# A change to a kernel

A Trainium2 kernel in raw Bass for eight cores. Each change is traced through the code before it is run; then its result is given, and at the end why.

## The inputs

From the reference program:

~~~python
D_MODEL = 2048
BATCH = 4
SEQ = 4096
DEPTH = 1
HEAD_DIM = 128
N_Q_HEADS = 8
N_KV_HEADS = 2
GQA_GROUP = N_Q_HEADS // N_KV_HEADS
ATTN_WIDTH = N_Q_HEADS * HEAD_DIM
KV_WIDTH = N_KV_HEADS * HEAD_DIM
CONV_WIDTH = D_MODEL - ATTN_WIDTH
CONV_GROUPS = 8
MIX_WIDTH = ATTN_WIDTH + CONV_WIDTH
CONV_K = 3
GRID_W = 64
Q_BLOCK = 128
ROPE_THETA = 10000.0
ROPE_AXIS_DIM = HEAD_DIM // 2
EPS = 1e-6
SPLIT_SIZES = (ATTN_WIDTH, KV_WIDTH, KV_WIDTH, ATTN_WIDTH,
               CONV_WIDTH, CONV_WIDTH, CONV_WIDTH, CONV_WIDTH)
IN_PROJ_WIDTH = sum(SPLIT_SIZES)
kernel_name = "hymba_gqa_axialrope_shortconv_block"
def setup_inputs(seed: int = 0) -> dict:
    key = jax.random.key(seed)
    ks = jax.random.split(key, 10)
    f32 = jnp.float32
    x = jax.random.normal(ks[0], (BATCH, SEQ, D_MODEL), f32)
    norm_in = 1.0 + 0.02 * jax.random.normal(ks[1], (DEPTH, D_MODEL), f32)
    w_in = jax.random.normal(ks[2], (DEPTH, D_MODEL, IN_PROJ_WIDTH), f32) * D_MODEL ** -0.5
    q_norm = 1.0 + 0.02 * jax.random.normal(ks[3], (DEPTH, HEAD_DIM), f32)
    k_norm = 1.0 + 0.02 * jax.random.normal(ks[4], (DEPTH, HEAD_DIM), f32)
    conv_w = jax.random.normal(ks[5], (DEPTH, CONV_K, CONV_WIDTH), f32) * CONV_K ** -0.5
    conv_b = 0.02 * jax.random.normal(ks[6], (DEPTH, CONV_WIDTH), f32)
    w_out = jax.random.normal(ks[7], (DEPTH, MIX_WIDTH, D_MODEL), f32) * MIX_WIDTH ** -0.5
    norm_final = 1.0 + 0.02 * jax.random.normal(ks[8], (D_MODEL,), f32)
    return {"x": x, "norm_in": norm_in, "w_in": w_in, "q_norm": q_norm, "k_norm": k_norm,
            "conv_w": conv_w, "conv_b": conv_b, "w_out": w_out, "norm_final": norm_final}
~~~

## The kernel

This version passes the check below. Parts that the changes do not touch are left out, as marked.

~~~python
import contextlib
import numpy as np
import concourse.bass as bass
import concourse.mybir as mybir
from concourse.bass_utils import run_bass_kernel_spmd
F32 = mybir.dt.float32
BF16 = mybir.dt.bfloat16
AF = mybir.ActivationFunctionType
ALU = mybir.AluOpType
AX = mybir.AxisListType
D = 2048
S = 4096
NB = 4
NCORES = 8
NQH = 8
KC = 16
OWN = 2048
NOT = OWN // 128
NKT = S // 128
NFR = NKT + 1
HALO = 0
NPAIR = NKT // 2
NQB = 4
NBLK = NQH * NQB
NST = 16
NSTEP = NBLK * NST
EPS = 1e-6
OFF_Q, OFF_K, OFF_V, OFF_GA, OFF_CB, OFF_CC, OFF_CX, OFF_GC = 0, 1024, 1280, 1536, 2560, 3584, 4608, 5632
SQ128 = float(np.sqrt(128.0))
CC, CX, CB, GC = 0, 1, 2, 3
def last_front(p):
    return 2 * p + 2
N1 = 32
CONV = [(CC, 0), (CX, 0), (CC, 1), (CX, 1), (CB, 0), (GC, 0), (CC, 2), (CX, 2), (CB, 1), (GC, 1),
        (CC, 3), (CX, 3), (CB, 2), (GC, 2), (CB, 3), (GC, 3)]
CONV += [(4 * j + kind, b) for j in range(1, 7) for kind in (CC, CX, CB, GC) for b in range(4)]
CONV += [(28 + kind, b) for kind in (CC, CX) for b in range(4)]
CONV += [(30, 0), (30, 1), (31, 0), (30, 2), (31, 1), (30, 3), (31, 2), (31, 3)]
CONV_AT = {slot: n for n, slot in enumerate(CONV)}
NCONV = len(CONV)
S1_COUNT = {4: 1, 5: 1, 17: 2, 18: 2, 19: 2}
S1_COUNT.update({f: 1 for f in list(range(8, 17)) + list(range(20, NFR))})
S1_FIRST = {f: sum(S1_COUNT.get(i, 0) for i in range(f)) for f in range(-1, NFR)}
S1_HALO = {5: 0, 23: 1}
def s1_slots(f):
    return range(S1_FIRST[f], S1_FIRST[f] + S1_COUNT.get(f, 0))
def w_home(wi):
    return wi % 4 if wi < 8 else wi % 2
def w_load_no(wi):
    return wi // 4 + 1 if wi < 8 else 3 + (wi - 8) // 2
def w_prev(wi):
    return wi - 4 if wi < 10 else wi - 2
NSLOT = [4] * 4 + [3] * 26 + [2, 0]
SLOT0 = [N1 + sum(NSLOT[:k]) for k in range(NBLK + 1)]
NSEG = [NSLOT[k] + (2 if k + 1 < NBLK else 0) for k in range(NBLK)]
SEG0 = [sum(NSEG[:k]) for k in range(NBLK + 1)]
def fill_upto(k, s):
    n = NSEG[k] * 8
    return 0 if s == 0 or n == 0 else 4 + (n - 4) * (s - 1) // (NST - 1)
def after_seg(k, seg):
    return [s for s in range(NST + 1) if fill_upto(k, s) >= 8 * (seg + 1)][0] if seg < NSEG[k] else NST
def seg_bank(k, seg):
    return 6 + (SEG0[k] + seg) % 2
def slot_block(n):
    return [k for k in range(NBLK) if SLOT0[k] <= n < SLOT0[k + 1]][0]
def conv_bank(n):
    if n < N1:
        return 6 + n % 2
    k = slot_block(n)
    i = n - SLOT0[k]
    return seg_bank(k, 1 if i == 0 else i + 2)
HALO_IN = {}
for _n in range(N1, NCONV):
    _k, _wi = slot_block(_n), CONV[_n][0]
    if _n - SLOT0[_k] == 2 and _wi % 4 in (CC, CX) and _wi not in HALO_IN.values():
        HALO_IN[_k] = _wi
def count_before(n, kind):
    return len([1 for wi, b in CONV[:n] if wi % 4 == kind])
def build_program():
    nc = bass.Bass("TRN2", target_bir_lowering=False)
    def din(name, shape, dt=F32):
        return nc.dram_tensor(name, list(shape), dt, kind="ExternalInput").ap()
    x_own = din("x_own", [OWN, D])
    x_oth = din("x_oth", [OWN, D])
    x_halo = din("x_halo", [2, D])
    wkv_d = din("wkv", [4, 128, 2048])
# ... lines 87 to 99 left out
    y = nc.dram_tensor("y", [OWN, D], F32, kind="ExternalOutput").ap()
    def sb(name, shape, dt=F32):
        return nc.alloc_sbuf_tensor(name, list(shape), dt)
    KT = sb("KT", [128, 2, S], BF16)
    V1 = sb("V1", [128, 2, NKT, 130], BF16)
    HN = sb("HN", [128, NQB, KC, 512], BF16)
    HH = sb("HH", [128, KC, 2], BF16)
    MIX = sb("MIX", [128, KC, OWN], BF16)
    PG = sb("PG", [128, 4, 1024], BF16)
    GT = sb("GT", [128, 2, 512], F32)
    OGQ = sb("OGQ", [128, 2, 512], BF16)
    QT0 = sb("QT0", [128, 512], BF16)
    WQA = sb("WQA", [128, 2, 2048], BF16)
    WR = sb("WR", [128, 2, 2048], BF16)
    U = sb("U", [128, OWN + 2], F32)
    QN = sb("QN", [128, 512], F32)
    RA = sb("RA", [128, 2, 256], F32)
    QB = sb("QB", [128, 4, 128], BF16)
    TAB = sb("TAB", [128, 4, 2, 64], F32)
    GQ = sb("GQ", [128, 128], F32)
    JNK = sb("JNK", [128, 2, 128], BF16)
    IDENT = sb("IDENT", [128, 128], BF16)
    SMALL = sb("SMALL", [128, 62], F32)
    PS = nc.alloc_psum_tensor("PS", [128, 8, 512], F32)
    RSC, RS4 = SMALL[:, 0:4], SMALL[:, 4:12]
    RL = SMALL[:, 12:20]
    NEGB, SM, MHALF = SMALL[:, 20:21], SMALL[:, 21:24], SMALL[:, 24:28]
    UHC = SMALL[:, 28:30]
    CONVW, CONVB = SMALL[:, 30:54], SMALL[:, 54:62]
    def flat_f32(view):
        return view.rearrange("p a b -> p (a b)").bitcast(F32)
    XS01 = flat_f32(MIX[:, 0:4, :])
    XS = [XS01[:, 0:2048], XS01[:, 2048:4096], flat_f32(WQA[:, :, :])]
    XH = flat_f32(PG[:, :, :])
    HNB = [MIX[:, 4, :], MIX[:, 5, :]]
    SQJ = MIX[:, 9, :]
    GB = flat_f32(MIX[:, 10:12, :])
    WKV = MIX[:, 12:16, :].rearrange("p a b -> p (a b)").rearrange("p (k c) -> p k c", k=KC)
    HNO = [PG[:, 2 * i:2 * i + 2, :].rearrange("p a b -> p (a b)").rearrange("p (k c) -> p k c", k=KC)
           for i in range(2)]
    QT = [QT0[:, :], OGQ[:, 1, :]]
    OG = OGQ[:, 0, :].rearrange("p (t d) -> p t d", t=4)
    TABK = [OGQ[:, i, :].bitcast(F32).rearrange("p (t c f) -> p t c f", t=2, c=2) for i in range(2)]
    GK = QT0[:, 0:256].bitcast(F32)
    PT = [PG[:, i, :].rearrange("p (a b) -> p a b", a=2) for i in range(3)]
    GATE = [GT[:, 0, :], PG[:, 3, :].bitcast(F32)]
    TC = GT[:, 1, :]
    WQ = WQA[:, 0, :].rearrange("p (k c) -> p k c", k=KC)
    WGA = WQA[:, 1, :].rearrange("p (k c) -> p k c", k=KC)
    WCF = [WR[:, 0, :], WR[:, 1, :], MIX[:, 6, :], MIX[:, 7, :]]
    WC = [w.rearrange("p (k c) -> p k c", k=KC) for w in WCF]
    V0 = V1[:, 0, :, :].rearrange("p a b -> p (a b)")
    WOUT = [KT[:, 0, 0:D], KT[:, 0, D:2 * D], V0[:, 0:D], V0[:, D:2 * D]]
# ... lines 153 to 155 left out
    GFIN = U[:, 0:2048]
    XO = [flat_f32(WR[:, :, :]), flat_f32(WQA[:, :, :]), flat_f32(PG[:, :, :])]
    OSJ = GT[:, :, :].rearrange("p a b -> p (a b)").bitcast(BF16)
    def x_src(f):
        if f == HALO:
            return x_halo[:, :], 2
        if f <= NOT:
            return x_own[(f - 1) * 128:f * 128, :], 128
        t = f - 1 - NOT
        return x_oth[t * 128:(t + 1) * 128, :], 128
    def x_buf(f):
        return XH if f == HALO else XS[(f - 1) % 3]
    def wait_x(eng, f):
        if f == HALO:
            eng.wait_ge(d_xh, 16)
        else:
            eng.wait_ge(d_x[(f - 1) % 3], 16 * ((f - 1) // 3 + 1))
    def rows(f):
        return 2 if f == HALO else 128
    def hn_dst(f, k0):
        if f == HALO:
            return HH[:, k0:k0 + 8, :]
        if f <= NOT:
            o = f - 1
            return HN[:, o // 4, k0:k0 + 8, (o % 4) * 128:(o % 4 + 1) * 128]
        return HNO[f % 2][:, k0:k0 + 8, :]
    def kv_banks(p):
        return 2 * (p % 2)
    with contextlib.ExitStack() as es:
        def sem(name):
            return es.enter_context(nc.semaphore(name))
# ... lines 187 to 193 left out
        d_tabq = sem("d_tabq")
        d_wc = [sem("d_wc%d" % i) for i in range(4)]
        d_wq = sem("d_wq")
        d_wga = sem("d_wga")
# ... lines 198 to 214 left out
        a_sq = sem("act_front_sq")
        a_ht = sem("act_hn")
        a_ssq = sem("act_qk_sq")
        a_v = sem("act_v")
# ... lines 219 to 240 left out
        v_mc = sem("dve_mix_c")
# ... lines 242 to 250 left out
        def wait_conv_read(eng, n):
            wi, b = CONV[n]
            j, kind = divmod(wi, 4)
            eng.wait_ge(conv_read[kind], 4 * j + b + 1)
        def wait_halo_read(eng, wi):
            eng.wait_ge(a_uh if wi % 4 == CC else v_halo, wi // 4 + 1)
        def wait_conv_done(eng, n):
            wi, b = CONV[n]
            j, kind = divmod(wi, 4)
            eng.wait_ge(s_conv[kind], 4 * j + b + 1)
        block = es.enter_context(nc.Block())
        @block.sync
        def _(sp):
            def load_x(f):
                src, n = x_src(f)
                if f >= 4:
                    sp.wait_ge(v_hn, f - 2)
                done = d_xh if f == HALO else d_x[(f - 1) % 3]
                sp.dma_start(out=x_buf(f)[0:n, :], in_=src).then_inc(done, 16)
            def load_tabk(p):
                if p >= 2:
                    sp.wait_ge(v_qb, p - 1)
                sp.dma_start(out=TABK[p % 2], in_=tabk_d[p]).then_inc(d_tabk[p % 2], 16)
            def load_tabq(k):
                qb = k % NQB
                if k > 0:
                    sp.wait_ge(v_qb, NPAIR + k)
                sp.dma_start(out=TAB[:, :, :, :], in_=tabq_d[qb]).then_inc(d_tabq, 16)
            def load_xo(t):
                if t >= 3:
                    sp.wait_ge(d_y[t % 3], 16 * (t // 3))
                sp.dma_start(out=XO[t % 3], in_=x_own[t * 128:(t + 1) * 128, :]).then_inc(d_xo[t % 3], 16)
# ... lines 283 to 289 left out
            for f in range(4, NFR):
# ... lines 291 to 293 left out
                if f == 6:
                    load_tabk(1)
                if f >= 10 and f % 2 == 0:
                    load_tabk((f - 6) // 2)
            load_tabk(NPAIR - 2)
            load_tabk(NPAIR - 1)
            load_tabq(0)
            for k in range(1, NBLK):
                load_tabq(k)
            sp.wait_ge(s_ga, NBLK)
            load_xo(1)
            sp.wait_ge(s_conv[GC], 32)
            load_xo(0)
            sp.wait_ge(v_mc, 32)
            sp.dma_start(out=GFIN, in_=gfin_d).then_inc(d_gfin, 16)
            sp.wait_ge(v_og, NBLK)
            load_xo(2)
            for t in range(NOT - 1):
# ... lines 312 to 320 left out
            for i in range(3):
                sp.wait_ge(d_y[i], 16 * (len(range(i, t, 3)) + (4 if i == t % 3 else 0)))
        @block.tensor
        def _(pe):
            def front_transposes(f):
                n = rows(f)
                pe.wait_ge(v_hn, f + 1)
                if f > 0:
                    pe.wait_ge(a_ht, f)
                    pe.wait_ge(v_ht, f)
                for kc in range(KC):
                    psb = PS[:, 4 + kc // 8, :].bitcast(BF16)
                    ins = pe.transpose(out=psb[:, (kc % 8) * 128:(kc % 8) * 128 + n],
                                       in_=HNB[f % 2][0:n, kc * 128:(kc + 1) * 128], identity=IDENT[0:n, 0:n])
                ins.then_inc(s_tr, 1)
            def kv_project(f):
                t = f - 1
                p = t // 2
                bank = kv_banks(p) + t % 2
                pe.wait_ge(a_ht, f + 1)
                pe.wait_ge(v_ht, f + 1)
                if t % 2 == 0 and p >= 2:
                    pe.wait_ge(v_qn, p - 1)
                    pe.wait_ge(a_v, p - 1)
                for kc in range(KC):
                    if t == 0 and kc % 4 == 0:
                        pe.wait_ge(d_wkv[kc // 4], 16)
                    if t < NOT:
                        lhsT = HN[:, t // 4, kc, (t % 4) * 128:(t % 4 + 1) * 128]
                    else:
                        lhsT = HNO[f % 2][:, kc, :]
                    ins = pe.matmul(out=PS[:, bank, :], lhsT=lhsT, rhs=WKV[:, kc, :],
                                    start=(kc == 0), stop=(kc == KC - 1))
                ins.then_inc(s_kv, 1)
            def k_transposes(p, bank):
                pe.wait_ge(v_qb, p + 1)
                psb = PS[:, bank, :].bitcast(BF16)
                for i in range(4):
                    ins = pe.transpose(out=psb[:, i * 128:(i + 1) * 128], in_=QB[:, i, :], identity=IDENT[:, :])
                ins.then_inc(s_kt, 1)
            def q_transposes(k, bank):
                pe.wait_ge(v_qb, NPAIR + k + 1)
                psb = PS[:, bank, :].bitcast(BF16)
                for i in range(4):
                    ins = pe.transpose(out=psb[:, i * 128:(i + 1) * 128], in_=QB[:, i, :], identity=IDENT[:, :])
                ins.then_inc(s_qt, 1)
            def o_transposes(k, bank):
                pe.wait_ge(v_og, k + 1)
                psb = PS[:, bank, :].bitcast(BF16)
                for i in range(4):
                    ins = pe.transpose(out=psb[:, i * 128:(i + 1) * 128], in_=OG[:, i, :], identity=IDENT[:, :])
                ins.then_inc(s_ot, 1)
            def token_major(w, k, bank, half):
                tt, kh = divmod(half, 2)
                for kc in range(kh * 8, kh * 8 + 8):
                    ins = pe.matmul(out=PS[:, bank, tt * 128:(tt + 1) * 128],
                                    lhsT=HN[:, k % NQB, kc, tt * 128:(tt + 1) * 128], rhs=w[:, kc, :],
                                    start=(kc == 0), stop=(kc == KC - 1))
                return ins
            def q_project(k, bank, half):
                if half == 0:
                    pe.wait_ge(d_wq, 16 * (k // NQB + 1))
                ins = token_major(WQ, k, bank, half)
                if half == 7:
                    ins.then_inc(s_q, 1)
            def gate_project(k, bank, half):
                if half == 0:
                    pe.wait_ge(d_wga, 16 * (k // NQB + 1))
                ins = token_major(WGA, k, bank, half)
                if half == 7:
                    ins.then_inc(s_ga, 1)
            def conv_project(n, kcs):
                wi, b = CONV[n]
                kind = wi % 4
                if kcs[0] == 0:
                    pe.wait_ge(d_wc[w_home(wi)], 16 * w_load_no(wi))
                for kc in kcs:
                    ins = pe.matmul(out=PS[:, conv_bank(n), :], lhsT=WC[w_home(wi)][:, kc, :], rhs=HN[:, b, kc, :],
                                    start=(kc == 0), stop=(kc == KC - 1))
                if kcs[-1] == KC - 1:
                    ins.then_inc(s_conv[kind], 1)
            def conv_halo(wi, bank, col):
                for kc in range(KC):
                    ins = pe.matmul(out=PS[:, bank, col:col + 2], lhsT=WC[w_home(wi)][:, kc, :],
                                    rhs=HH[:, kc, :], start=(kc == 0), stop=(kc == KC - 1))
                ins.then_inc(s_hcc if wi % 4 == CC else s_hcx, 1)
            def scores(e):
                k, s = divmod(e, NST)
                h = k // NQB
                if s == 0:
                    pe.wait_ge(v_qt, k + 1)
                if e >= 2:
                    pe.wait_ge(a_ex, e - 1)
                for i in range(2):
                    kt = 2 * s + i
                    ins = pe.matmul(out=PS[:, 2 * (e % 2) + i, :], lhsT=KT[:, h // 4, kt * 128:(kt + 1) * 128],
                                    rhs=QT[k % 2], start=True, stop=True)
                ins.then_inc(s_qk, 1)
            def values(e):
                k, s = divmod(e, NST)
                h = k // NQB
                pe.wait_ge(a_ex, e + 1)
                if s == 0 and k > 0:
                    pe.wait_ge(v_og, k)
                for i in range(2):
                    kt = 2 * s + i
                    for qt in range(4):
                        ins = pe.matmul(out=PS[:, 4 + qt // 2, (qt % 2) * 256:(qt % 2) * 256 + 129],
                                        lhsT=PT[e % 3][:, i, qt * 128:(qt + 1) * 128], rhs=V1[:, h // 4, kt, 0:129],
                                        start=(kt == 0 and qt % 2 == 0), stop=(kt == NKT - 1), skip_group_check=True)
                ins.then_inc(s_pv, 1)
            def fill(k, seg, half):
                n0 = SLOT0[k]
                bank, other = seg_bank(k, seg), seg_bank(k, seg + 1)
                if seg == 0:
                    if half == 0:
                        wait_conv_read(pe, n0 - 2)
                        if k - 1 in HALO_IN and NSLOT[k - 1] == 3:
                            wait_halo_read(pe, HALO_IN[k - 1])
                    if half == 6 and k > 0:
                        wait_conv_read(pe, n0 - 1)
                        o_transposes(k - 1, other)
                    q_project(k + 1, bank, half)
                elif seg == 1:
                    if half == 0:
                        if k > 0:
                            pe.wait_ge(v_ma, k)
                        else:
                            wait_conv_read(pe, n0 - 1)
                    conv_project(n0, range(2 * half, 2 * half + 2))
                elif seg == 2:
                    if half == 0:
                        pe.wait_ge(v_qn, NPAIR + k + 2)
                    gate_project(k + 1, bank, half)
                elif seg == 3:
                    if half == 0:
                        wait_conv_read(pe, n0)
                    if half == 4:
                        pe.wait_ge(v_gate, k + 2)
                        q_transposes(k + 1, other)
                    conv_project(n0 + 1, range(2 * half, 2 * half + 2))
                elif seg == 4:
                    if half == 0:
                        pe.wait_ge(v_qt, k + 2)
                    if half == 4 and k in HALO_IN:
                        wait_conv_read(pe, n0 + 1)
                        conv_halo(HALO_IN[k], other, 0)
                    conv_project(n0 + 2, range(2 * half, 2 * half + 2))
                else:
                    if half == 0:
                        wait_conv_read(pe, n0 + 1)
                        if k in HALO_IN:
                            wait_halo_read(pe, HALO_IN[k])
                    conv_project(n0 + 3, range(2 * half, 2 * half + 2))
            pe.wait_ge(d_id, 16)
            front_transposes(0)
            for f in range(NFR):
                if f + 1 < NFR:
                    if f - 1 in S1_HALO:
                        pe.wait_ge(v_halo, S1_HALO[f - 1] + 1)
                    if f >= 6 and f % 2 == 0:
                        pe.wait_ge(a_kt, (f - 6) // 2 + 1)
                    front_transposes(f + 1)
                if f > 0:
                    kv_project(f)
                if f >= 5 and f % 2 == 1:
                    pe.wait_ge(v_ht, min(f + 2, NFR))
                    k_transposes((f - 5) // 2, 5)
                for n in s1_slots(f):
                    if n >= 2:
                        wait_conv_read(pe, n - 2)
                    conv_project(n, range(KC))
                if f in S1_HALO:
                    pe.wait_ge(a_ht, f + 2)
                    conv_halo(4 * S1_HALO[f] + CC, 4, 0)
                    conv_halo(4 * S1_HALO[f] + CX, 4, 2)
            for half in range(8):
                q_project(0, 4, half)
            pe.wait_ge(a_kt, NPAIR - 2)
            k_transposes(NPAIR - 2, 5)
            wait_conv_read(pe, N1 - 4)
            conv_project(N1 - 2, range(KC))
            pe.wait_ge(v_qn, NPAIR - 1)
            pe.wait_ge(a_v, NPAIR - 1)
            for half in range(8):
                gate_project(0, 1, half)
            pe.wait_ge(a_kt, NPAIR - 1)
            k_transposes(NPAIR - 1, 5)
            wait_conv_read(pe, N1 - 3)
            conv_project(N1 - 1, range(KC))
            pe.wait_ge(v_qn, NPAIR + 1)
            q_transposes(0, 4)
            pe.wait_ge(v_gate, 1)
            scores(0)
            for k in range(NBLK):
                for s in range(NST):
                    e = k * NST + s
                    if e == 0:
                        pe.wait_ge(v_qn, NPAIR)
                        pe.wait_ge(a_v, NPAIR)
                    if e + 1 < NSTEP:
                        scores(e + 1)
                    for hq in range(fill_upto(k, s), fill_upto(k, s + 1)):
                        fill(k, *divmod(hq, 8))
                    if k == NBLK - 1 and s == 2:
                        wait_conv_read(pe, NCONV - 2)
                        o_transposes(k - 1, seg_bank(k, 0))
                    values(e)
            for t in range(NOT):
                if t == 0:
                    pe.wait_ge(a_ex, NSTEP)
                    pe.wait_ge(v_mc, 32)
                elif t == 1:
                    pe.wait_ge(v_og, NBLK)
                    pe.wait_ge(v_ma, NBLK)
                else:
                    pe.wait_ge(v_oa, t - 1)
                pe.wait_ge(v_ma, NBLK - NQB + t // 4 + 1)
                for db in range(4):
                    for ec in range(KC):
                        if t == 0 and db == 0 and ec % 4 == 0:
                            pe.wait_ge(d_wo[ec // 4], 64)
                        ins = pe.matmul(out=PS[:, 4 * (t % 2) + db, :], lhsT=MIX[:, ec, t * 128:(t + 1) * 128],
                                        rhs=WOUT[ec][:, db * 512:(db + 1) * 512],
                                        start=(ec == 0), stop=(ec == KC - 1))
                    if t == NOT - 1 and db < 3:
                        ins.then_inc(s_op, 1)
                    if t == 0 and db == 1:
                        pe.wait_ge(v_ma, NBLK - 1)
                        o_transposes(NBLK - 1, 7)
                ins.then_inc(s_op, 1)
        @block.scalar
        def _(act):
            def front_square(f):
                n = rows(f)
                wait_x(act, f)
                if f > 0:
                    act.wait_ge(a_sq, f)
                if f >= 4:
                    act.wait_ge(v_hn, f - 3)
                act.activation(out=SQJ[0:n, :], in_=x_buf(f)[0:n, :], func=AF.Square,
                               accum_out=RSC[0:n, f % 4:f % 4 + 1]).then_inc(a_sq, 1)
            def front_copy(f):
                n = rows(f)
                act.wait_ge(s_tr, f + 1)
                src = PS[:, 4, :].bitcast(BF16).rearrange("p (a b) -> p a b", a=8)[:, :, 0:n]
                act.copy(out=hn_dst(f, 0), in_=src).then_inc(a_ht, 1)
            def row_squares(n, src):
                for i in range(4):
                    c = 4 * n + i
                    if c >= 2:
                        act.wait_ge(a_ssq, c - 1)
                    if i == 0 and n >= 2:
                        act.wait_ge(v_qn, n - 1)
                    col = (n % 2) * 4 + i
                    act.activation(out=JNK[:, c % 2, :], in_=src(i), func=AF.Square,
                                   accum_out=RS4[:, col:col + 1]).then_inc(a_ssq, 1)
            def k_squares(p):
                b = kv_banks(p)
                act.wait_ge(s_kv, 2 * p + 2)
                row_squares(p, lambda i: PS[:, b + i % 2, (i // 2) * 128:(i // 2 + 1) * 128])
            def q_squares(k, bank):
                act.wait_ge(s_q, k + 1)
                row_squares(NPAIR + k, lambda i: PS[:, bank, i * 128:(i + 1) * 128])
            def v_copy(p):
                b = kv_banks(p)
                act.wait_ge(s_kv, 2 * p + 2)
                src = PS[:, b:b + 2, 256:512].rearrange("p t (h d) -> p h t d", h=2)
                act.copy(out=V1[:, :, 2 * p:2 * p + 2, 0:128], in_=src).then_inc(a_v, 1)
            def kt_copy(p, bank):
                act.wait_ge(s_kt, p + 1)
                src = PS[:, bank, :].bitcast(BF16)[:, 0:512].rearrange("p (h c) -> p h c", h=2)
                act.copy(out=KT[:, :, p * 256:(p + 1) * 256], in_=src).then_inc(a_kt, 1)
            def conv_evict(n):
                wi, b = CONV[n]
                j, kind = divmod(wi, 4)
                bank = conv_bank(n)
                if kind == CC:
                    act.wait_ge(s_conv[CC], 4 * j + b + 1)
                    if j > 0:
                        act.wait_ge(v_mc, 4 * (j - 1) + min(b + 2, 4))
                    act.copy(out=U[:, 1 + b * 512:1 + (b + 1) * 512], in_=PS[:, bank, :]).then_inc(a_cc, 1)
                elif kind == GC:
                    act.wait_ge(s_conv[GC], 4 * j + b + 1)
                    act.wait_ge(v_cb, count_before(n, CB))
                    if count_before(n, GC) > 0:
                        act.wait_ge(v_mc, count_before(n, GC))
                    act.activation(out=TC, in_=PS[:, bank, :], func=AF.Tanh, scale=0.5).then_inc(a_tg, 1)
            def halo_evict(j, bank):
                act.wait_ge(s_hcc, j + 1)
                if j < 2:
                    act.wait_ge(s_hcx, j + 1)
                if j > 0:
                    act.wait_ge(v_halo, j)
                act.copy(out=UHC, in_=PS[:, bank, 0:2]).then_inc(a_uh, 1)
            def gate_tanh(k, bank):
                act.wait_ge(s_ga, k + 1)
                if k >= 2:
                    act.wait_ge(v_og, k - 1)
                act.activation(out=GATE[k % 2], in_=PS[:, bank, :], func=AF.Tanh, scale=0.5).then_inc(a_tga, 1)
            for f in range(3):
                front_square(f)
            front_copy(0)
            for f in range(NFR):
                for n in s1_slots(f - 1):
                    conv_evict(n)
                if f - 1 in S1_HALO:
                    halo_evict(S1_HALO[f - 1], 4)
                if f + 1 < NFR:
                    front_copy(f + 1)
                if f >= 3 and f % 2 == 1:
                    v_copy((f - 3) // 2)
                    k_squares((f - 3) // 2)
                if f + 3 < NFR:
                    front_square(f + 3)
                if f >= 5 and f % 2 == 1:
                    kt_copy((f - 5) // 2, 5)
            v_copy(NPAIR - 1)
            k_squares(NPAIR - 1)
            conv_evict(N1 - 3)
            q_squares(0, 4)
            kt_copy(NPAIR - 2, 5)
            conv_evict(N1 - 2)
            gate_tanh(0, 1)
            kt_copy(NPAIR - 1, 5)
            conv_evict(N1 - 1)
            act.wait_ge(v_const, 1)
            for k in range(NBLK):
                n0 = SLOT0[k]
                for s in range(NST):
                    e = k * NST + s
                    act.wait_ge(s_qk, e + 1)
                    if e >= 3:
                        act.wait_ge(s_pv, e - 2)
                    act.activation(out=PT[e % 3], in_=PS[:, 2 * (e % 2):2 * (e % 2) + 2, :], func=AF.Exp,
                                   bias=NEGB, scale=1.0).then_inc(a_ex, 1)
                    if s == 0 and k > 0:
                        conv_evict(n0 - 1)
                    if s == after_seg(k, 0) and k + 1 < NBLK:
                        q_squares(k + 1, seg_bank(k, 0))
                    if s == after_seg(k, 1) and k + 1 < NBLK:
                        conv_evict(n0)
                    if s == after_seg(k, 2) and k + 1 < NBLK:
                        gate_tanh(k + 1, seg_bank(k, 2))
                    if s == after_seg(k, 3) and NSLOT[k] >= 3:
                        conv_evict(n0 + 1)
                    if s == min(after_seg(k, 3) + 2, 15) and k in HALO_IN and HALO_IN[k] % 4 == CC:
                        halo_evict(HALO_IN[k] // 4, seg_bank(k, 3))
                    if s == after_seg(k, 4) and NSLOT[k] == 4:
                        conv_evict(n0 + 2)
            for t in range(NOT - 1):
                act.wait_ge(v_oa, t + 1)
                if t > 0:
                    act.wait_ge(a_osq, t)
                if t >= 4:
                    act.wait_ge(v_yo, t - 3)
# ... lines 677 to 684 left out
        def _(dve):
            chain = [0]
            def ch(ins):
                ins.then_inc(v_ch, 1)
                chain[0] += 1
            def ch_wait():
                dve.wait_ge(v_ch, chain[0])
            def front_ms(f):
                n = rows(f)
                dve.wait_ge(a_sq, f + 1)
                dve.tensor_scalar(out=RSC[0:n, f % 4:f % 4 + 1], in0=RSC[0:n, f % 4:f % 4 + 1], scalar1=1.0 / D,
                                  scalar2=EPS, op0=ALU.mult, op1=ALU.add).then_inc(v_ms, 1)
            def front_scale(f):
                n = rows(f)
                dve.wait_ge(p_pow, f + 1)
                if f >= 2:
                    dve.wait_ge(s_tr, f - 1)
                if f == 0:
                    dve.wait_ge(d_gb, 16)
                dve.scalar_tensor_tensor(out=HNB[f % 2][0:n, :], in0=x_buf(f)[0:n, :],
                                         scalar=RSC[0:n, f % 4:f % 4 + 1], in1=GB[0:n, :],
                                         op0=ALU.mult, op1=ALU.mult).then_inc(v_hn, 1)
            def front_copy(f):
                n = rows(f)
                dve.wait_ge(s_tr, f + 1)
                src = PS[:, 5, :].bitcast(BF16).rearrange("p (a b) -> p a b", a=8)[:, :, 0:n]
                dve.tensor_copy(out=hn_dst(f, 8), in_=src).then_inc(v_ht, 1)
            def qk_ms(n):
                dve.wait_ge(a_ssq, 4 * n + 4)
                c = (n % 2) * 4
                dve.tensor_scalar(out=RS4[:, c:c + 4], in0=RS4[:, c:c + 4], scalar1=1.0 / 128, scalar2=EPS,
                                  op0=ALU.mult, op1=ALU.add).then_inc(v_qms, 1)
            def qk_norm(n, src, gain):
                dve.wait_ge(p_qpow, n + 1)
                for i in range(4):
                    c = (n % 2) * 4 + i
                    ins = dve.scalar_tensor_tensor(out=QN[:, i * 128:(i + 1) * 128], in0=src(i),
                                                   scalar=RS4[:, c:c + 1], in1=gain, op0=ALU.mult, op1=ALU.mult)
                ins.then_inc(v_qn, 1)
            def rope(n, x1, x2, ct, st, ta, tb, o1, o2):
                dve.wait_ge(v_qn, n + 1)
                dve.tensor_tensor(out=ta, in0=x2, in1=st, op=ALU.mult)
                dve.tensor_tensor(out=tb, in0=x1, in1=st, op=ALU.mult)
                ch(dve.tensor_tensor(out=x1, in0=x1, in1=ct, op=ALU.mult))
                ch(dve.tensor_tensor(out=x2, in0=x2, in1=ct, op=ALU.mult))
                dve.wait_ge(v_ch, chain[0] - 1)
                dve.tensor_tensor(out=o1, in0=x1, in1=ta, op=ALU.subtract)
                ch_wait()
                dve.tensor_tensor(out=o2, in0=x2, in1=tb, op=ALU.add).then_inc(v_qb, 1)
            def k_post(p):
# ... lines 735 to 739 left out
                X = QN[:, :].rearrange("p (h t s f) -> p h t s f", h=2, t=2, s=2)
                T = TABK[p % 2]
                ct = T[:, :, 0, :].unsqueeze(1).to_broadcast([128, 2, 2, 64])
                st = T[:, :, 1, :].unsqueeze(1).to_broadcast([128, 2, 2, 64])
                A = RA[:, 0, :].rearrange("p (h t f) -> p h t f", h=2, t=2)
                B = RA[:, 1, :].rearrange("p (h t f) -> p h t f", h=2, t=2)
                O = QB[:, :, :].rearrange("p (h t) (s f) -> p h t s f", h=2, s=2)
                rope(p, X[:, :, :, 0, :], X[:, :, :, 1, :], ct, st, A, B, O[:, :, :, 0, :], O[:, :, :, 1, :])
            def q_post(k, bank):
                n = NPAIR + k
                qk_norm(n, lambda i: PS[:, bank, i * 128:(i + 1) * 128], GQ[:, :])
                dve.wait_ge(d_tabq, 16 * (k + 1))
                if k == 0:
                    dve.wait_ge(s_kt, NPAIR)
                else:
                    dve.wait_ge(s_qt, k)
                X = QN[:, :].rearrange("p (t s f) -> p t s f", t=4, s=2)
                A = RA[:, 0, :].rearrange("p (t f) -> p t f", t=4)
                B = RA[:, 1, :].rearrange("p (t f) -> p t f", t=4)
                O = QB[:, :, :].rearrange("p t (s f) -> p t s f", s=2)
                rope(n, X[:, :, 0, :], X[:, :, 1, :], TAB[:, :, 0, :], TAB[:, :, 1, :], A, B,
                     O[:, :, 0, :], O[:, :, 1, :])
            def qt_copy(k, bank):
                dve.wait_ge(s_qt, k + 1)
                dve.tensor_copy(out=QT[k % 2], in_=PS[:, bank, :].bitcast(BF16)[:, 0:512]).then_inc(v_qt, 1)
            def gate(k, bank):
                dve.wait_ge(a_tga, k + 1)
                dve.scalar_tensor_tensor(out=GATE[k % 2], in0=GATE[k % 2], scalar=1.0, in1=PS[:, bank, :],
                                         op0=ALU.add, op1=ALU.mult).then_inc(v_gate, 1)
            def normalise(k):
                dve.wait_ge(s_pv, (k + 1) * NST)
                c = (k % 2) * 4
                sums = PS[:, 4:6, :].rearrange("p a (b c) -> p a b c", b=2)[:, :, :, 128]
                ch(dve.reciprocal(out=RL[:, c:c + 4].rearrange("p (a b) -> p a b", a=2), in_=sums))
                ch_wait()
                dve.wait_ge(v_gate, k + 1)
                if k > 0:
                    dve.wait_ge(s_ot, k)
                for qt in range(4):
                    o = PS[:, 4 + qt // 2, (qt % 2) * 256:(qt % 2) * 256 + 128]
                    ins = dve.scalar_tensor_tensor(out=OG[:, qt, :], in0=o, scalar=RL[:, c + qt:c + qt + 1],
                                                   in1=GATE[k % 2][:, qt * 128:(qt + 1) * 128],
                                                   op0=ALU.mult, op1=ALU.mult)
                ins.then_inc(v_og, 1)
            def ot_copy(k, bank):
                h, qb = divmod(k, NQB)
                dve.wait_ge(s_ot, k + 1)
                dve.tensor_copy(out=MIX[:, h, qb * 512:(qb + 1) * 512],
                                in_=PS[:, bank, :].bitcast(BF16)[:, 0:512]).then_inc(v_ma, 1)
            taps_at = {}
            def conv_taps(n):
                wi, b = CONV[n]
                j = wi // 4
                u0 = 1 + b * 512
                dve.wait_ge(v_cx, 4 * j + min(b + 2, 4))
                dve.wait_ge(v_halo, j + 1)
                if count_before(n, CB) > 0:
                    dve.wait_ge(v_cb, count_before(n, CB))
                if count_before(n, GC) > 0:
                    dve.wait_ge(v_mc, count_before(n, GC))
                ch(dve.tensor_scalar(out=TC, in0=U[:, u0:u0 + 512], scalar1=CONVW[:, 3 * j + 1:3 * j + 2],
                                     scalar2=CONVB[:, j:j + 1], op0=ALU.mult, op1=ALU.add))
                ch_wait()
                ch(dve.scalar_tensor_tensor(out=TC, in0=U[:, u0 - 1:u0 + 511], scalar=CONVW[:, 3 * j:3 * j + 1],
                                            in1=TC, op0=ALU.mult, op1=ALU.add))
                ch_wait()
                ch(dve.scalar_tensor_tensor(out=TC, in0=U[:, u0 + 1:u0 + 513],
                                            scalar=CONVW[:, 3 * j + 2:3 * j + 3], in1=TC,
                                            op0=ALU.mult, op1=ALU.add))
                taps_at[n] = chain[0]
            def conv_evict(n, taps_done=False):
                wi, b = CONV[n]
                j, kind = divmod(wi, 4)
                c = 4 * j + b
                bank = conv_bank(n)
                u0 = 1 + b * 512
                zb = U[:, u0 - 1:u0 + 511]
                if kind == CX:
                    dve.wait_ge(a_cc, c + 1)
                    dve.wait_ge(s_conv[CX], c + 1)
                    dve.tensor_tensor(out=U[:, u0:u0 + 512], in0=PS[:, bank, :], in1=U[:, u0:u0 + 512],
                                      op=ALU.mult).then_inc(v_cx, 1)
                elif kind == CB:
                    if not taps_done:
                        conv_taps(n)
                    dve.wait_ge(v_ch, taps_at[n])
                    dve.wait_ge(s_conv[CB], c + 1)
                    dve.tensor_tensor(out=U[:, u0 - 1:u0 + 511], in0=PS[:, bank, :], in1=TC,
                                      op=ALU.mult).then_inc(v_cb, 1)
                elif kind == GC:
                    dve.wait_ge(a_tg, c + 1)
                    dve.scalar_tensor_tensor(out=TC, in0=TC, scalar=1.0, in1=PS[:, bank, :],
                                             op0=ALU.add, op1=ALU.mult).then_inc(v_sg, 1)
                    dve.wait_ge(v_sg, c + 1)
                    dve.wait_ge(v_cb, c + 1)
                    dve.scalar_tensor_tensor(out=MIX[:, 8 + j, b * 512:(b + 1) * 512], in0=zb, scalar=0.5, in1=TC,
                                             op0=ALU.mult, op1=ALU.mult).then_inc(v_mc, 1)
            def halo_evict(j, bank, col):
                dve.wait_ge(a_uh, j + 1)
                dve.wait_ge(s_hcx, j + 1)
                dve.tensor_tensor(out=U[:, 0:1], in0=PS[:, bank, col:col + 1], in1=UHC[:, 0:1], op=ALU.mult)
                dve.tensor_tensor(out=U[:, OWN + 1:OWN + 2], in0=PS[:, bank, col + 1:col + 2], in1=UHC[:, 1:2],
                                  op=ALU.mult).then_inc(v_halo, 1)
            front_ms(0)
            front_ms(1)
            front_scale(0)
            front_scale(1)
            front_copy(0)
            for f in range(NFR):
                if f + 2 < NFR:
                    front_ms(f + 2)
                for n in s1_slots(f - 1):
                    conv_evict(n)
                if f - 1 in S1_HALO:
                    halo_evict(S1_HALO[f - 1], 4, 2)
                if f + 1 < NFR:
                    front_copy(f + 1)
                if f + 2 < NFR:
                    front_scale(f + 2)
                if f == 2:
                    dve.wait_ge(d_const, 64)
                    ch(dve.reduce_max(out=SM[:, 0:1], in_=GQ[:, :], axis=AX.X, apply_absolute_value=True))
                    ch(dve.reduce_max(out=SM[:, 1:2], in_=GK, axis=AX.X, apply_absolute_value=True))
                    ch_wait()
                    ch(dve.tensor_tensor(out=SM[:, 2:3], in0=SM[:, 0:1], in1=SM[:, 1:2], op=ALU.mult))
                    ch_wait()
                    ch(dve.tensor_scalar(out=NEGB, in0=SM[:, 2:3], scalar1=-SQ128, scalar2=None, op0=ALU.mult))
                    ch_wait()
                    dve.tensor_scalar(out=GQ[:, :], in0=GQ[:, :], scalar1=1.0 / SQ128, scalar2=None,
                                      op0=ALU.mult).then_inc(v_const, 1)
                    dve.wait_ge(v_const, 1)
                if f >= 3 and f % 2 == 1:
                    qk_ms((f - 3) // 2)
                if f >= 4 and f % 2 == 0:
                    k_post((f - 4) // 2)
            qk_ms(NPAIR - 1)
            conv_evict(N1 - 3)
            k_post(NPAIR - 1)
            qk_ms(NPAIR)
            conv_evict(N1 - 2)
            gate(0, 1)
            q_post(0, 4)
            conv_evict(N1 - 1)
            qt_copy(0, 4)
            for k in range(NBLK):
                n0 = SLOT0[k]
                if k > 0:
                    early = CONV[n0 - 1][0] % 4 == CB
                    if early:
                        conv_taps(n0 - 1)
                    normalise(k - 1)
                    conv_evict(n0 - 1, early)
                    ot_copy(k - 1, seg_bank(k, 0 if k == NBLK - 1 else 1))
                if k + 1 < NBLK:
                    qk_ms(NPAIR + k + 1)
                    q_post(k + 1, seg_bank(k, 0))
                    conv_evict(n0)
                    gate(k + 1, seg_bank(k, 2))
                    qt_copy(k + 1, seg_bank(k, 2))
                    if NSLOT[k] >= 3:
                        conv_evict(n0 + 1)
                    if k in HALO_IN and HALO_IN[k] % 4 == CX:
                        halo_evict(HALO_IN[k] // 4, seg_bank(k, 3), 0)
                    if NSLOT[k] == 4:
                        conv_evict(n0 + 2)
            normalise(NBLK - 1)
            ot_copy(NBLK - 1, 7)
            dve.wait_ge(d_gfin, 16)
            for t in range(NOT - 1):
                xo = XO[t % 3]
                c = t % 4
                dve.wait_ge(d_xo[t % 3], 16 * (t // 3 + 1))
                dve.wait_ge(s_op, t + 1)
                dve.tensor_tensor(out=xo, in0=PS[:, 4 * (t % 2):4 * (t % 2) + 4, :].rearrange("p a b -> p (a b)"),
                                  in1=xo, op=ALU.add).then_inc(v_oa, 1)
                dve.wait_ge(a_osq, t + 1)
                dve.tensor_scalar(out=RSC[:, c:c + 1], in0=RSC[:, c:c + 1], scalar1=1.0 / D, scalar2=EPS,
                                  op0=ALU.mult, op1=ALU.add).then_inc(v_oms, 1)
                dve.wait_ge(p_opow, t + 1)
                dve.wait_ge(v_oa, t + 1)
                dve.scalar_tensor_tensor(out=xo, in0=xo, scalar=RSC[:, c:c + 1], in1=GFIN,
# ... lines 921 to 947 left out
        def _(pool):
            def front_pow(f):
                n = rows(f)
                pool.wait_ge(v_ms, f + 1)
                r = RSC[0:n, f % 4:f % 4 + 1]
                pool.tensor_tensor(out=r, in0=r, in1=MHALF[0:n, 0:1], op=ALU.pow).then_inc(p_pow, 1)
            def qk_pow(n):
                pool.wait_ge(v_qms, n + 1)
                r = RS4[:, (n % 2) * 4:(n % 2) * 4 + 4]
                pool.tensor_tensor(out=r, in0=r, in1=MHALF, op=ALU.pow).then_inc(p_qpow, 1)
            def load_conv(wi):
                if wi >= 4:
                    wo = w_prev(wi)
                    wait_conv_done(pool, CONV_AT[(wo, 3)])
                    if wo % 4 == CC:
                        pool.wait_ge(s_hcc, wo // 4 + 1)
                    if wo % 4 == CX:
                        pool.wait_ge(s_hcx, wo // 4 + 1)
                pool.dma_start(out=WCF[w_home(wi)], in_=wcv_d[wi]).then_inc(d_wc[w_home(wi)], 16)
            pool.dma_start(out=IDENT[:, :], in_=ident_d).then_inc(d_id, 16)
            for c in range(4):
# ... lines 969 to 975 left out
            for f in range(NFR):
                if f + 2 < NFR:
                    front_pow(f + 2)
                if f >= 3 and f % 2 == 1:
                    qk_pow((f - 3) // 2)
                if f == 2:
# ... lines 982 to 1004 left out
            qk_pow(NPAIR)
            for k in range(NBLK):
                if k + 1 < NBLK:
                    qk_pow(NPAIR + k + 1)
                for wi in range(10, 32):
                    if k == (slot_block(CONV_AT[(wi - 2, 3)]) + 1 if CONV_AT[(wi - 2, 3)] >= N1 else 0):
                        load_conv(wi)
                h = k // NQB
                if k % NQB == 2 and h + 1 < NQH:
                    pool.wait_ge(s_q, k + 2)
                    pool.dma_start(out=WQA[:, 0, :], in_=wq_d[h + 1]).then_inc(d_wq, 16)
                    pool.wait_ge(s_ga, k + 2)
                    pool.dma_start(out=WQA[:, 1, :], in_=wga_d[h + 1]).then_inc(d_wga, 16)
                if k == 17:
                    pool.wait_ge(s_pv, 16 * NST)
                    for i in range(4):
                        pool.dma_start(out=WOUT[i], in_=wout_d[i]).then_inc(d_wo[0], 16)
                for r in {NBLK - 3: (0,), NBLK - 2: (1, 2)}.get(k, ()):
                    pool.wait_ge(s_ga, NBLK - NQB + r + 1)
                    wait_conv_done(pool, CONV_AT[(31, r)])
                    for i in range(4):
                        pool.dma_start(out=WOUT[4 * (r + 1) + i], in_=wout_d[4 * (r + 1) + i]).then_inc(d_wo[r + 1], 16)
            for t in range(NOT):
                pool.wait_ge(v_oms, t + 1)
                r = RSC[:, t % 4:t % 4 + 1] if t < NOT - 1 else RL[:, 7:8]
                pool.tensor_tensor(out=r, in0=r, in1=MHALF[:, 0:1], op=ALU.pow).then_inc(p_opow, 1)
    return nc
def _rope_tables():
    grid_w = 64
    nrows = S // grid_w
    row = np.repeat(np.arange(nrows, dtype=np.float32), grid_w)
    col = np.tile(np.arange(grid_w, dtype=np.float32), nrows)
    inv_freq = (np.float32(10000.0) ** (-(np.arange(0, 64, 2, dtype=np.float32)) / np.float32(64.0))).astype(np.float32)
    ang_r = (row[:, None] * inv_freq[None, :]).astype(np.float32)
    ang_c = (col[:, None] * inv_freq[None, :]).astype(np.float32)
    tab = np.zeros((S, 2, 64), dtype=np.float32)
    tab[:, 0, 0:32] = np.cos(ang_r)
    tab[:, 0, 32:64] = np.cos(ang_c)
    tab[:, 1, 0:32] = np.sin(ang_r)
    tab[:, 1, 32:64] = np.sin(ang_c)
    return tab
def _chunked(w):
    return w.reshape(KC, 128, w.shape[1]).transpose(1, 0, 2)
_NC_CACHE = {}
def kernel(x, norm_in, w_in, q_norm, k_norm, conv_w, conv_b, w_out, norm_final):
# ... lines 1050 to 1102 left out
~~~

## The check

Each version is built for the chip and then run in the instruction-level simulator with its race detector on. The run must end, and the outputs must be finite and agree with the reference within bounds. A version can fail by a data race, a semaphore race, a deadlock, NaN or inf, wrong values, a read of memory that it has not written, or a refusal by the build. The simulator fills memory that was never written with NaN and refuses most reads of bytes that still belong to an earlier tile. The race detector takes semaphore waits and drains, with what follows from them, as order. Queue order serves between TensorE's matmuls and transposes, except in the row-tile case below; on another engine it does not order a compute instruction's write after an earlier compute instruction's read, whatever the distance. It also counts as data races, when nothing orders them, two engines on one PSUM bank and 32-partition quadrant, reads included; two matmuls from different row tiles of one tiling mode into one bank and quadrant; and two Pool instructions in which different Q7 cores both read or both write the same 16 partitions, the cores being counted from each operand's start partition. A wait on an engine's compute instruction covers its earlier compute instructions. Most reads of SBUF or PSUM bytes last written under another tensor's name are refused, padding included.

## Change 1, to the kernel above

~~~diff
--- before.py
+++ after.py
@@ -35,7 +35,7 @@
         (CC, 3), (CX, 3), (CB, 2), (GC, 2), (CB, 3), (GC, 3)]
 CONV += [(4 * j + kind, b) for j in range(1, 7) for kind in (CC, CX, CB, GC) for b in range(4)]
 CONV += [(28 + kind, b) for kind in (CC, CX) for b in range(4)]
-CONV += [(30, 0), (30, 1), (31, 0), (30, 2), (31, 1), (30, 3), (31, 2), (31, 3)]
+CONV += [(30, 0), (30, 1), (30, 2), (31, 0), (31, 1), (31, 2), (30, 3), (31, 3)]
 CONV_AT = {slot: n for n, slot in enumerate(CONV)}
 NCONV = len(CONV)
 S1_COUNT = {4: 1, 5: 1, 17: 2, 18: 2, 19: 2}
@@ -50,13 +50,15 @@
     return wi // 4 + 1 if wi < 8 else 3 + (wi - 8) // 2
 def w_prev(wi):
     return wi - 4 if wi < 10 else wi - 2
-NSLOT = [4] * 4 + [3] * 26 + [2, 0]
+NSLOT = [4] * 3 + [3] * 27 + [2, 1]
 SLOT0 = [N1 + sum(NSLOT[:k]) for k in range(NBLK + 1)]
 NSEG = [NSLOT[k] + (2 if k + 1 < NBLK else 0) for k in range(NBLK)]
 SEG0 = [sum(NSEG[:k]) for k in range(NBLK + 1)]
 def fill_upto(k, s):
     n = NSEG[k] * 8
-    return 0 if s == 0 or n == 0 else 4 + (n - 4) * (s - 1) // (NST - 1)
+    if k == NBLK - 1:
+        return 0 if s == 0 else min(n, 2 + s)
+    return 0 if s == 0 else 4 + (n - 4) * (s - 1) // (NST - 1)
 def after_seg(k, seg):
     return [s for s in range(NST + 1) if fill_upto(k, s) >= 8 * (seg + 1)][0] if seg < NSEG[k] else NST
 def seg_bank(k, seg):
@@ -68,6 +70,8 @@
         return 6 + n % 2
     k = slot_block(n)
     i = n - SLOT0[k]
+    if k == NBLK - 1:
+        return seg_bank(k, 0)
     return seg_bank(k, 1 if i == 0 else i + 2)
 HALO_IN = {}
 for _n in range(N1, NCONV):
@@ -432,7 +436,14 @@
             def fill(k, seg, half):
                 n0 = SLOT0[k]
                 bank, other = seg_bank(k, seg), seg_bank(k, seg + 1)
-                if seg == 0:
+                if k == NBLK - 1:
+                    if half == 0:
+                        wait_conv_read(pe, n0 - 2)
+                    if half == 6:
+                        wait_conv_read(pe, n0 - 1)
+                        o_transposes(k - 1, other)
+                    conv_project(n0, range(2 * half, 2 * half + 2))
+                elif seg == 0:
                     if half == 0:
                         wait_conv_read(pe, n0 - 2)
                         if k - 1 in HALO_IN and NSLOT[k - 1] == 3:
@@ -486,14 +497,14 @@
                 if f >= 5 and f % 2 == 1:
                     pe.wait_ge(v_ht, min(f + 2, NFR))
                     k_transposes((f - 5) // 2, 5)
+                if f in S1_HALO:
+                    pe.wait_ge(a_ht, f + 2)
+                    conv_halo(4 * S1_HALO[f] + CC, 4, 0)
+                    conv_halo(4 * S1_HALO[f] + CX, 4, 2)
                 for n in s1_slots(f):
                     if n >= 2:
                         wait_conv_read(pe, n - 2)
                     conv_project(n, range(KC))
-                if f in S1_HALO:
-                    pe.wait_ge(a_ht, f + 2)
-                    conv_halo(4 * S1_HALO[f] + CC, 4, 0)
-                    conv_halo(4 * S1_HALO[f] + CX, 4, 2)
             for half in range(8):
                 q_project(0, 4, half)
             pe.wait_ge(a_kt, NPAIR - 2)
@@ -522,14 +533,10 @@
                         scores(e + 1)
                     for hq in range(fill_upto(k, s), fill_upto(k, s + 1)):
                         fill(k, *divmod(hq, 8))
-                    if k == NBLK - 1 and s == 2:
-                        wait_conv_read(pe, NCONV - 2)
-                        o_transposes(k - 1, seg_bank(k, 0))
                     values(e)
             for t in range(NOT):
                 if t == 0:
                     pe.wait_ge(a_ex, NSTEP)
-                    pe.wait_ge(v_mc, 32)
                 elif t == 1:
                     pe.wait_ge(v_og, NBLK)
                     pe.wait_ge(v_ma, NBLK)
@@ -547,6 +554,7 @@
                         ins.then_inc(s_op, 1)
                     if t == 0 and db == 1:
                         pe.wait_ge(v_ma, NBLK - 1)
+                        pe.wait_ge(v_mc, 32)
                         o_transposes(NBLK - 1, 7)
                 ins.then_inc(s_op, 1)
         @block.scalar
@@ -658,7 +666,7 @@
                         conv_evict(n0 - 1)
                     if s == after_seg(k, 0) and k + 1 < NBLK:
                         q_squares(k + 1, seg_bank(k, 0))
-                    if s == after_seg(k, 1) and k + 1 < NBLK:
+                    if s == after_seg(k, 0 if k == NBLK - 1 else 1):
                         conv_evict(n0)
                     if s == after_seg(k, 2) and k + 1 < NBLK:
                         gate_tanh(k + 1, seg_bank(k, 2))
@@ -889,7 +897,7 @@
                         conv_taps(n0 - 1)
                     normalise(k - 1)
                     conv_evict(n0 - 1, early)
-                    ot_copy(k - 1, seg_bank(k, 0 if k == NBLK - 1 else 1))
+                    ot_copy(k - 1, seg_bank(k, 1))
                 if k + 1 < NBLK:
                     qk_ms(NPAIR + k + 1)
                     q_post(k + 1, seg_bank(k, 0))
@@ -902,6 +910,8 @@
                         halo_evict(HALO_IN[k] // 4, seg_bank(k, 3), 0)
                     if NSLOT[k] == 4:
                         conv_evict(n0 + 2)
+                else:
+                    conv_evict(n0)
             normalise(NBLK - 1)
             ot_copy(NBLK - 1, 7)
             dve.wait_ge(d_gfin, 16)
~~~

### Trace

1. The hunks in order.
   - CONV tail: reorders the j=7 CB/GC slots 120 to 127.
   - NSLOT: 4x3, 3x27, 2, 1. `fill_upto` gains a k=31 form.
   - `conv_bank`: for block 31 returns `seg_bank(k, 0)`.
   - `fill`: gains a k=31 branch with slot 127 and o_transposes(30).
   - Front loop: `conv_halo` for S1_HALO moves ahead of the `s1_slots(f)` loop (bank 4, WC, HH, s_hcc, s_hcx).
   - Block loop: drops the s==2 o_transposes and its wait.
   - Output: `v_mc, 32` moves from the start of t=0 to after db=1.
   - Scalar and vector: slot 127 is evicted in block 31, and ot_copy(30) uses `seg_bank(k, 1)`.

2. Slot counts. 12 + 81 + 2 + 1 = 96 and NCONV = 128 = 32 + 96. SLOT0 is 32, 36, 40, 44, then 44 + 3(k-3), so SLOT0[30] = 125, SLOT0[31] = 127 and SLOT0[32] = 128. SEG0[31] = 18 + 135 + 4 = 157, so block 31 seg 0 is bank 7 and seg 1 is bank 6. The sizes agree.

3. Does the new tail keep TC safe? The order is (30,0) (30,1) (30,2) (31,0) (31,1) (31,2) (30,3) (31,3). Taps for slot 126 wait v_cb 31 and v_mc 31. The Tanh of slot 125 waits v_cb 31 and v_mc 30, and that of slot 127 waits v_cb 32 and v_mc 31. All counts are reached by earlier slots, and zb ranges U[0:512], U[512:1024] and so on do not overlap later taps. Closed by the `count_before` waits.

4. Weight loads under the new blocks. wi=31 loads at pool k = slot_block(119)+1 = 29, after qk_pow(NPAIR+30), which needs only block 29 seg 0. Its first use is slot 123, block 29 seg 3. wi=30 loads at k=27 and is first used at slot 120, block 28. For wi 10 to 29 the first use is 5 slots after (wi-2,3), hence at least one block later and never in seg 0. WOUT r=0 at k=29 waits for slot 123, r=1 for 124 and r=2 for 125, each after the CB slot of the same b on PE. No cycle.

5. HALO_IN. Third slots are 34 (wi 8), 38 (9), 49 (12), 52 (13), 64 (16), 70 (17), 82, 85, 97, 100, 112 and 118, covering wi 20, 21, 24, 25, 28 and 29 as well. Each later CC and CX weight gets one halo, after its own `conv_project` on PE has waited for the weight. Only blocks 0 and 1 are four-slot halo blocks, covered by seg 5's `wait_halo_read`; the others are covered by the next seg 0.

6. Block 31 fill. `fill_upto(31, s)` gives 0, 3, 4, 5, 6, 7, 8, so halves 0-2 fall at s=0, half 6 at s=4 and half 7 at s=5. Bank 7 last held gate(31) and q_transposes(31). `scores(496)`, issued in block 30 at s=15, waits v_qt 32, so those reads are over. Half 6 waits for slot 126's read and v_og 31 before writing bank 6. DVE issues both before `ot_copy(30)`, which then meets s_ot 31. `after_seg(31, 0)` is 6, so Act evicts slot 127 after PE's s=5 half. No deadlock.

7. Output. t=0 reads MIX columns 0:128, that is b=0 only. PE has already waited, at half 6 of block 31, for the DVE read of slot 126, which follows the MIX write of (31,0) on DVE; a wait covers earlier instructions. o_transposes(31, 7) waits v_mc 32, so bank 7's slot 127 read is over, and tokens of t≥1 follow that wait. Closed by `pe.wait_ge(v_mc, 32)` in its new place.

8. The moved front halo. Which waits does `conv_halo` itself have? Its body is a loop of matmuls with `lhsT=WC[w_home(wi)][:, kc, :]` and a final `then_inc`; there is no wait for the weights. The only printed PE wait on them is in `conv_project`: `if kcs[0] == 0: pe.wait_ge(d_wc[w_home(wi)], 16 * w_load_no(wi))`.

9. Trip f=5. S1_COUNT has 4:1 and 5:1, so s1_slots(4) = [0] and s1_slots(5) = [1]. CONV[0] = (0, 0), so d_wc[0] ≥ 16 is waited at f=4. CONV[1] = (1, 0) is the first slot of wi=1, and its d_wc[1] ≥ 16 wait stands at f=5 inside the slot loop. After the change, `conv_halo(4 * 0 + CX, 4, 2)` runs before that loop and reads WC[1] = WR[:, 1, :] with d_wc[1] never waited by PE. The writer is `pool.dma_start(out=WCF[w_home(wi)], ...).then_inc(d_wc[w_home(wi)], 16)`.

10. Does anything else order that DMA before the read? The waits ahead of it at f=5 are d_id, v_hn, a_ht, v_ht, v_qb, v_qn, a_v and d_wkv, d_wc[0]. The Trainium skill's DMA page says only the full completion count means the data has landed, and that DMAs through the same engine or queue are not ordered, so the d_wc[0] or d_wkv waits do not cover WR[:, 1, :]. No printed engine waits d_wc[1] on PE's behalf. The read is unordered with the DMA write.

11. Trip f=23. Counts up to f=22: 1 + 1 + 9 (f 8 to 16) + 6 (f 17 to 19) + 3 = 20, so s1_slots(23) = [20] and CONV[20] = (5, 0). Again the CX halo, wi=5 in home 1, precedes the first wait for d_wc[1] ≥ 32. There pool's second load may still be overwriting wi=1's weights. The same fault, a second time. The CC halo at f=23 uses wi=4, which slot 16 waited for earlier.

12. Bank 4 for the halo: `pe.wait_ge(a_ht, f + 2)` still precedes it, and the later `v_halo` wait before the next transposes is unchanged. Only the weight order broke. The pool's initial loading lines are left out; they can set when the load starts, but the waits that PE has passed before this halo do not show its completion.

13. Weighing: the tail rework closes at every place tried. The moved halo loses the weight wait that slots 1 and 20 supplied, on every schedule, first at f=5. Late data could also show as a read of unwritten WR bytes, but the unordered DMA write against the PE read exists whatever the timing. The forecast is a data race on WR[:, 1, :].

Verdict before the run: it fails with a data race (chance of passing: 4 in 100).

### Result

The version failed with a data race.

~~~text
RaceCondition: Single-core race (core 0)
READ(WR) without proper synchronization with prior op WRITE(WR) that updates d_wc1 to 16, but this READ only waited on d_wc1 >= 0. The prior op is SDMA packets on SWDGE queue 0 (qPoolDynamic) engines 0,1,2,3,4,5,6,7,8,9,10,11,12,13,14,15 (#6 on engine 0).
Prior Instruction I-21183 :  PL DMACopy out=[dt.bfloat16@WR_set+2048:[[4096, 128], [1, 2048]]] in=[dt.float32@wcv_set+262144:[[2048, 128], [1, 2048]]] queue=qPoolDynamic mode=Copy oob_is_err=True cce_op=AluOpType.bypass single_packet=False ant_dge_precooked=False  update:S[d_wc1]+=16
Current Instruction I-551 :  PE Matmult out=[dt.float32@PS_set+2050:[[4096, 128], [1, 2]]] in=[dt.bfloat16@HH_set:[[32, 128], [1, 2]], dt.bfloat16@WR_set+2048:[[4096, 128], [1, 128]]] start_tensor_calc=True stop_tensor_calc=False tile_size=(128, 128) tile_position=(0, 0) 
~~~

## Trying a fix

Steps 8 to 10 found this fault: I-551 is the CX halo at PS column 2050, I-21183 the load behind d_wc1 at 16, and PE had waited for 0. Step 11 names the same slip for wi=5. Placing the weight wait inside `conv_halo` cures both and keeps the move.

~~~diff
--- before.py
+++ after.py
@@ -405,4 +405,5 @@
                     ins.then_inc(s_conv[kind], 1)
             def conv_halo(wi, bank, col):
+                pe.wait_ge(d_wc[w_home(wi)], 16 * w_load_no(wi))
                 for kc in range(KC):
                     ins = pe.matmul(out=PS[:, bank, col:col + 2], lhsT=WC[w_home(wi)][:, kc, :],
~~~

The halo now waits for d_wc[1] at 16 on trip 5 and at 32 on trip 23. Slots 1 and 20 ask for the same counts directly afterwards, so no cycle is added. Elsewhere the wait repeats one already passed. The next load into the same home waits for s_hcc or s_hcx, so its increment is ordered after the wait. The remaining risk is a fault in the reworked tail that this race hid; its counts and banks close on recounting. Chance of passing: 89 in 100.

The patched version passed the check.

The pass confirms that `conv_halo` lacked the wait for its weights at trip 5. For trip 23 the lack follows from the code; no run showed it apart. The patch cures the fault and keeps the halo ahead of the slots. On the block-loop halos the added wait repeats one already passed and adds no order. The reworked tail passed only together with the rest, and the patched version was not run on a chip.

## Why change 1 failed

The rule that decides the case is in the message, and the Trainium skill's DMA page agrees: only the full count of 16 shows that the data has landed. Before the change, slot 1 of `s1_slots(5)` ran ahead of the halo and its wait in `conv_project` served both.

A chip is exposed too, since nothing makes PE wait for the load. Whether the data would really be late depends on left-out Pool lines and was not run.

The trace in hindsight. Steps 8 and 9 decided it, and they hold: `conv_halo` has no weight wait, and the one that served it stood in the slot loop, now behind the halo. Step 11's second fault recounts correctly: slot 20 is (5, 0), needing d_wc[1] ≥ 32. The failing run stopped earlier, so that one was not run alone; the patched version lacks it, because the wait inside `conv_halo` asks for 32 when wi=5. Step 12 leaned on left-out Pool lines for the load's start only. The pass of the patched version, which leaves the tail rework alone, agrees with steps 2 to 7.

To carry over. When instructions are moved ahead of a block on the same engine, list the waits inside that block, and check whether the moved instructions relied on one of them for order with a DMA or another engine.
